# A change to a kernel

A Trainium2 kernel in Tile. Each change is traced through the code before it is run; then its result is given, and at the end why.

## The inputs

From the reference program:

~~~python
D_MODEL = 1024
BATCH = 1
SEQ = 1024
DEPTH = 1
N_GROUPS = 4
GROUP_WIDTH = D_MODEL // N_GROUPS
D_MIX = N_GROUPS * GROUP_WIDTH
CONV_KERNEL = 31
MLA_HEADS = 4
MLA_NOPE = 64
MLA_ROPE = 32
MLA_V = GROUP_WIDTH // MLA_HEADS
MLA_Q_RANK = 192
MLA_KV_RANK = 128
ROPE_BASE = 10000.0
ATTN_BLOCK = 128
POOL_WINDOWS = (2, 4, 8, 16)
POOL_CH = GROUP_WIDTH // len(POOL_WINDOWS)
GMLP_HEADS = 4
GMLP_HEAD_DIM = GROUP_WIDTH // GMLP_HEADS
GMLP_CHUNK = 128
D_FF = 4 * D_MODEL
NORM_EPS = 1e-6
D_CONV_IN = 2 * GROUP_WIDTH
D_MLA_IN = MLA_Q_RANK + MLA_KV_RANK + MLA_ROPE
D_POOL_IN = GROUP_WIDTH
D_GMLP_IN = 2 * GROUP_WIDTH
D_IN = D_CONV_IN + D_MLA_IN + D_POOL_IN + D_GMLP_IN
kernel_name = "hybrid_parallel_head_group_trunk"
_drawn_inputs = setup_inputs
def setup_inputs(seed: int = 0) -> dict:
    key = jax.random.key(seed)
    ks = jax.random.split(key, 24)
    def normal(k, shape, scale):
        return jax.random.normal(k, shape, jnp.float32) * scale
    def gain(k, shape):
        return 1.0 + normal(k, shape, 0.05)
    positions = (jnp.arange(SEQ, dtype=jnp.int32)[None, :]
                 + jax.random.randint(ks[1], (BATCH, 1), 0, 1024, dtype=jnp.int32))
    return {
        'x': normal(ks[0], (BATCH, SEQ, D_MODEL), 1.0),
        'positions': positions,
        'mix_norm_g': gain(ks[2], (DEPTH, D_MODEL)),
        'w_in': normal(ks[3], (DEPTH, D_MODEL, D_IN), D_MODEL ** -0.5),
        'conv_dw_w': normal(ks[4], (DEPTH, CONV_KERNEL, GROUP_WIDTH), CONV_KERNEL ** -0.5),
        'conv_dw_b': normal(ks[5], (DEPTH, GROUP_WIDTH), 0.02),
        'conv_ln_g': gain(ks[6], (DEPTH, GROUP_WIDTH)),
        'conv_ln_b': normal(ks[7], (DEPTH, GROUP_WIDTH), 0.02),
        'conv_pw_w': normal(ks[8], (DEPTH, GROUP_WIDTH, GROUP_WIDTH), GROUP_WIDTH ** -0.5),
        'mla_q_norm_g': gain(ks[9], (DEPTH, MLA_Q_RANK)),
        'mla_w_uq': normal(ks[10], (DEPTH, MLA_Q_RANK, MLA_HEADS * (MLA_NOPE + MLA_ROPE)), MLA_Q_RANK ** -0.5),
        'mla_kv_norm_g': gain(ks[11], (DEPTH, MLA_KV_RANK)),
        'mla_w_ukv': normal(ks[12], (DEPTH, MLA_KV_RANK, MLA_HEADS * (MLA_NOPE + MLA_V)), MLA_KV_RANK ** -0.5),
        'pool_w': normal(ks[13], (DEPTH, len(POOL_WINDOWS), POOL_CH, POOL_CH), POOL_CH ** -0.5),
        'pool_scale': gain(ks[14], (DEPTH, GROUP_WIDTH)),
        'gmlp_norm_g': gain(ks[15], (DEPTH, GROUP_WIDTH)),
        'gmlp_ws': normal(ks[16], (DEPTH, GMLP_HEADS, GMLP_CHUNK, GMLP_CHUNK), GMLP_CHUNK ** -0.5),
        'gmlp_bs': 1.0 + normal(ks[17], (DEPTH, GMLP_HEADS, GMLP_CHUNK), 0.1),
        'group_norm_g': gain(ks[18], (DEPTH, N_GROUPS, GROUP_WIDTH)),
        'w_out': normal(ks[19], (DEPTH, D_MIX, D_MODEL), D_MIX ** -0.5),
        'ffn_norm_g': gain(ks[20], (DEPTH, D_MODEL)),
        'w_ff1': normal(ks[21], (DEPTH, D_MODEL, D_FF), D_MODEL ** -0.5),
        'w_ff2': normal(ks[22], (DEPTH, D_FF, D_MODEL), D_FF ** -0.5),
        'final_norm_g': gain(ks[23], (D_MODEL,)),
    }
def setup_inputs(seed=0):
    import zlib
    import numpy as np
    out = dict(_drawn_inputs(seed))
    spreads = {}
    factors = {'conv_dw_b': 3.403,
     'conv_ln_b': 7.512,
     'mla_q_norm_g': 2.918,
     'pool_scale': 3.129,
     'gmlp_norm_g': 5.846}
    for name, (base, spread) in spreads.items():
        noise = np.random.default_rng([zlib.crc32(name.encode()), seed]).standard_normal(out[name].shape)
        drawn = base * np.exp(spread * noise) if base else spread * noise
        out[name] = __import__('jax').numpy.asarray(drawn.astype(out[name].dtype))
    for name, factor in factors.items():
        out[name] = (out[name] * factor).astype(out[name].dtype)
    return out
~~~

## The kernel

This version passes the check below. Parts that the changes do not touch are left out, as marked.

~~~python
import math
import numpy as np
import concourse.bass as bass
from concourse import mybir
F32 = mybir.dt.float32
F32R = mybir.dt.float32r
BF16 = mybir.dt.bfloat16
I32 = mybir.dt.int32
AF = mybir.ActivationFunctionType
ALU = mybir.AluOpType
AX = mybir.AxisListType
P = 128
NW = 5
NRAW = 2
NB = 8
NM = 2
NPT = 10
LIFT = 2000
T = 1024
NT = T // P
D = 1024
KD = D // P
FF = 4096
NFT = FF // P
GW = 256
CK = 31
NH = 4
EPS = 1e-6
NEG = -(2.0 ** 100)
QK_SCALE = 96 ** -0.5
WINDOWS = (2, 4, 8, 16)
TWO_PI = 2.0 * math.pi
# ... lines 33 to 35 left out
MAGIC = 1.5 * 2.0 ** 23
C_PS = 0
C_LNG = 2
C_LNB = 4
C_DWB = 6
C_QG0 = 8
C_G1 = 9
C_KVG = 10
C_GG = 11
C_BS = 19
C_INVF = 23
C_PHASE = 24
C_PHN = 25
C_SIGN = 26
C_INVW = 27
C_RC = 29
C_DWW = 61
C_MIXG = C_DWW + 2 * CK
C_FFNG = C_MIXG + KD
NCOL = C_FFNG + KD
def trunk_kernel(tc, a):
# ... lines 57 to 61 left out
    with (
        tc.tile_pool(name="sb", bufs=1) as sb,
        tc.tile_pool(name="ps", bufs=1, space=bass.MemoryType.PSUM) as ps,
    ):
        _trunk(tc, nc, act, dve, pool, pe, sb, ps, a)
def _trunk(tc, nc, act, dve, pool, pe, sb, ps, a):
    LO, HI = slice(0, 64), slice(64, 128)
    PASSES = ((0, 0), (0, 1), (1, 0))
    def const(shape, name, dt=F32):
        return sb.tile(shape, dt, tag=name, name=name)
    BUFS = {"A": 8, "B": NB, "O": 4, "P": 4, "K": 4, "V": 4, "Z": 4}
    def U(tag, name, shape, dt=F32):
        return sb.tile([P] + shape, dt, tag=tag, name=name, bufs=BUFS[tag])
    def pair(tag, name, shape):
        return [U(tag, name + "_h", shape, F32R), U(tag, name + "_l", shape, F32R)]
    def M(name, shape):
        return sb.tile([P] + shape, F32, tag="M", name=name, bufs=NM)
    def N(name):
        return sb.tile([P, 512], F32, tag="N", name=name, bufs=1)
    def small(n, name, bufs=2):
        return sb.tile([P, n], F32, tag=name, name=name, bufs=bufs)
    def X(name):
        return ps.tile([P, 1024], F32, tag="X", name=name, bufs=2)
    def W(name):
        return ps.tile([P, 512], F32, tag="W", name=name, bufs=2)
    def K(name):
        return ps.tile([P, 512], F32, tag="K", name=name, bufs=1)
    def O(name):
        return ps.tile([P, 512], F32, tag="O", name=name, bufs=1)
    def split(h, l, src):
        act.activation(h, src, AF.Copy)
        dve.tensor_sub(l, src, h.bitcast(F32))
    def split_scaled(h, l, src, col):
        act.activation(h, src, AF.Copy, scale=col)
        dve.scalar_tensor_tensor(l, src, col, h.bitcast(F32), ALU.mult, ALU.subtract)
    def load_raw(src, n, name):
        raw = sb.tile([P, 1024], F32, tag="raw", name=name, bufs=NRAW)
        nc.sync.dma_start(raw[:, :n], src)
        return raw
    def split_w(raw, n, name, col=None):
        w = sb.tile([P, 2, 1024], F32R, tag="w", name=name, bufs=NW)
        if col is None:
            split(w[:, 0, :n], w[:, 1, :n], raw[:, :n])
        else:
            split_scaled(w[:, 0, :n], w[:, 1, :n], raw[:, :n], col)
        return w
    def load_w(src, n, name, col=None):
        return split_w(load_raw(src, n, name + "_raw"), n, name, col)
    def mm3(out, lhs, rhs, start, stop):
        for i, (x, y) in enumerate(PASSES):
            pe.matmul(out, lhs(x), rhs(y), start=start and i == 0, stop=stop and i == 2)
    def power(out, ssq, n, name, scale, expo):
        ms = small(n, name + "_ms")
        pool.tensor_scalar(ms, ssq, scale, EPS, ALU.mult, ALU.add)
        pool.tensor_tensor(out, ms, expo[:, :n], ALU.pow)
    def rstd(ssq, n, name, scale=1.0):
        rs = small(n, name + "_rs")
        power(rs, ssq, n, name, scale, nhalf)
        return rs
    cols = const([P, NCOL], "cols")
    ident = const([P, P], "ident")
# ... lines 123 to 126 left out
    nhalf = const([P, 8], "nhalf")
# ... lines 128 to 141 left out
    xT = [[None] * 4, [None] * 4]
    xraw = {}
    def load_xT(hf, kk):
        xraw[hf, kk] = U("O", "xraw", [1024])
        nc.sync.dma_start(xraw[hf, kk], a["xT"][hf, kk])
    def split_xT(hf, kk):
        raw = xraw[hf, kk]
        xT[hf][kk] = pair("BA"[hf == 0], "xT%d%d" % (hf, kk), [2, 512])
        for j in range(2):
            split_scaled(xT[hf][kk][0][:, j, :], xT[hf][kk][1][:, j, :], raw[:, j * 512:(j + 1) * 512],
                         cols[:, C_MIXG + 2 * kk + j:C_MIXG + 2 * kk + j + 1])
    def xk(hf, k, y, lo=0, hi=512):
        return xT[hf][k // 2][y][:, k % 2, lo:hi]
    xin = []
    def load_x(t):
        xin.append(U("V", "xin", [D]))
        nc.sync.dma_start(xin[t], a["x"][t])
    def x_stats(hf, rb):
        for t in range(4 * hf, 4 * hf + 4):
            xi = xin[t]
            act.activation(xi, xi, AF.Square, accum_out=ssx[:, t:t + 1])
        sl = slice(4 * hf, 4 * hf + 4)
        power(rx[:, sl], ssx[:, sl], 4, "xs", 1.0 / D, nhalf)
        b = W("rbb")
        for j in range(4):
            pe.transpose(b[:, j * P:(j + 1) * P], rx[:, 4 * hf + j:4 * hf + j + 1].broadcast_to([P, P]), ident)
        act.activation(rb[:, hf * 512:(hf + 1) * 512], b, AF.Copy)
    def zmm(b, w, hf, ks=range(KD)):
        for k in ks:
            mm3(b, lambda x: w[:, x, k * P:(k + 1) * P], lambda y: xk(hf, k, y), k == 0, k == KD - 1)
    ycv = [None, None]
    acc = [None, None]
    def conv_gate(i, hf, b):
        sl = slice(hf * 512, (hf + 1) * 512)
        th = M("th", [512])
        dve.tensor_mul(th, b[:, 512:], rb[:, sl])
        dve.scalar_tensor_tensor(ycv[i][:, sl], b[:, 0:512], 0.5, rb[:, sl], ALU.mult, ALU.mult)
        act.activation(th, th, AF.Tanh, scale=0.5)
        dve.scalar_tensor_tensor(ycv[i][:, sl], th, 1.0, ycv[i][:, sl], ALU.add, ALU.mult)
    load_xT(0, 0)
    wraw = [load_raw(a["w_cm"][0], 1024, "wcm0_raw")]
    load_xT(0, 1)
    wraw.append(load_raw(a["w_cm"][1], 1024, "wcm1_raw"))
    load_xT(0, 2)
    load_xT(0, 3)
    split_xT(0, 0)
    wcm = [split_w(wraw[0], 1024, "wcm0")]
    split_xT(0, 1)
    wcm.append(split_w(wraw[1], 1024, "wcm1"))
    wraw.append(load_raw(a["w_cm"][2], 1024, "wcm2_raw"))
    wraw.append(load_raw(a["w_cm"][3], 1024, "wcm3_raw"))
    for t in range(4):
        load_x(t)
    for kk in range(4):
        load_xT(1, kk)
    for t in range(4, 8):
        load_x(t)
    split_xT(0, 2)
    split_xT(0, 3)
    b = X("zc")
    for k in range(KD):
        zmm(b[:, 0:512], wcm[0], 0, [k])
        zmm(b[:, 512:], wcm[1], 0, [k])
    for i in (2, 3):
        wcm.append(split_w(wraw[i], 1024, "wcm%d" % i))
    rb = U("P", "rb", [T])
    x_stats(0, rb)
    for kk in range(4):
        split_xT(1, kk)
    x_stats(1, rb)
    nc.scalar.dma_start(gmg, a["gm_g"].partition_broadcast(P))
    mload = load_raw(a["masks"], 384, "mload")
    act.activation(identb, ident, AF.Copy)
    act.activation(maskb, mload[:, 0:256], AF.Copy)
    act.activation(rmat, mload[:, 256:384], AF.Copy)
    dve.tensor_scalar(lnhalf, cols[:, C_LNG:C_LNG + 4], 0.5, None, ALU.mult)
    for i in range(2):
        ycv[i] = U("P", "ycv%d" % i, [T])
    conv_gate(0, 0, b)
    for i, hf in ((1, 0), (0, 1), (1, 1)):
        b = X("zc")
        zmm(b[:, 0:512], wcm[2 * i], hf)
        zmm(b[:, 512:], wcm[2 * i + 1], hf)
        conv_gate(i, hf, b)
    def tap0(i):
        acc[i] = U("K", "acc%d" % i, [T])
        act.activation(acc[i], ycv[i], AF.Identity, scale=cols[:, C_DWW + i * CK + CK - 1:C_DWW + i * CK + CK],
                       bias=cols[:, C_DWB + i:C_DWB + i + 1])
    tap0(0)
    tap0(1)
    def lag(i, k):
        return cols[:, C_DWW + i * CK + CK - 1 - k:C_DWW + i * CK + CK - k], ycv[i][:, :T - k], acc[i][:, k:]
    for k in range(1, NPT + 1):
        c, ya, aa = lag(1, k)
        tap = U("Z", "tap", [T])
        act.activation(tap[:, :T - k], ya, AF.Copy, scale=c)
        pool.tensor_tensor(aa, aa, tap[:, :T - k], ALU.add)
    def conv_taps():
        todo = [(0, k) for k in range(1, CK)]
        for j, k in enumerate(range(NPT + 1, CK)):
            todo.insert(2 * j + NPT + 1, (1, k))
        for i, k in todo:
            c, ya, aa = lag(i, k)
            dve.scalar_tensor_tensor(aa, ya, c, aa, ALU.mult, ALU.add)
    zp = [None, None]
    for i in range(2):
        w = load_w(a["w_cm"][4 + i], 1024, "wp%d" % i)
        b = X("zp")
        for hf in range(2):
            zmm(b[:, hf * 512:(hf + 1) * 512], w, hf)
        zp[i] = U("K", "zp%d" % i, [T])
        dve.tensor_mul(zp[i], b, rb)
    def addsh(dst, src, sh, rows):
        pool.tensor_tensor(dst[rows, sh:], src[rows, sh:], src[rows, :T - sh], ALU.add)
        pool.tensor_scalar(dst[rows, :sh], src[rows, :sh], 1.0, 0.0, ALU.mult, ALU.add)
# ... lines 257 to 262 left out
    ALL = slice(0, P)
# ... lines 264 to 275 left out
    CS = const([P, T], "CS")
# ... lines 277 to 288 left out
    act.activation(CS[HI, :], ang[HI, :], AF.Sin, scale=cols[HI, C_SIGN:C_SIGN + 1])
    def token_major(src, width, name, evac, after):
        w = [load_w(src[s], 2 * width, name + str(s)) for s in range(4)]
        for hf in range(2):
            for jp in range(2):
                b = X(name)
                for s in range(4):
                    for j in range(2):
                        lo = (2 * jp + j) * P
                        for kk in range(2):
                            k = 2 * s + kk
                            mm3(b[:, j * 512:j * 512 + width], lambda x: xk(hf, k, x, lo, lo + P),
                                lambda y: w[s][:, y, kk * width:(kk + 1) * width], k == 0, k == KD - 1)
                for j in range(2):
                    evac(hf, 2 * jp + j, b[:, j * 512:(j + 1) * 512])
            after(hf)
    ug, vg = [None, None], [None, None]
    def evac_gmlp(hf, j, b):
        t = 4 * hf + j
        if j == 0:
            ug[hf], vg[hf] = U("V", "ug%d" % hf, [4, GW]), U("V", "vg%d" % hf, [4, GW])
        ssq = small(1, "gssq")
        act.activation(ug[hf][:, j, :], b[:, 0:GW], AF.Copy, scale=rx[:, t:t + 1])
        act.activation(vg[hf][:, j, :], b[:, GW:2 * GW], AF.Copy, scale=rx[:, t:t + 1])
        act.activation(b[:, GW:2 * GW], b[:, GW:2 * GW], AF.Square, scale=rx[:, t:t + 1], accum_out=ssq)
        rs = rstd(ssq, 1, "gr", 1.0 / GW)
        v = vg[hf][:, j, :]
        dve.scalar_tensor_tensor(v, v, rs, gmg, ALU.mult, ALU.mult)
    zmla = [None] * 4
    def evac_mla(hf, j, b):
        t = 4 * hf + j
        if j % 2 == 0:
            zmla[t // 2] = U("Z", "zmla%d" % (t // 2), [2, 384])
        z = zmla[t // 2][:, j % 2, :]
        ssq = small(2, "mssq")
        act.activation(z[:, 0:352], b[:, 0:352], AF.Copy, scale=rx[:, t:t + 1])
        act.activation(b[:, 0:128], z[:, 0:128], AF.Square, scale=128 ** -0.5, accum_out=ssq[:, 0:1])
        act.activation(b[:, 128:320], z[:, 128:320], AF.Square, scale=192 ** -0.5, accum_out=ssq[:, 1:2])
        pool.tensor_scalar(z[:, 352:368], z[:, 336:352], 1.0, 0.0, ALU.mult, ALU.add)
        pool.tensor_scalar(z[:, 368:384], z[:, 320:336], 1.0, 0.0, ALU.mult, ALU.add)
        rs = rstd(ssq, 2, "mr")
        dve.tensor_scalar(z[:, 0:128], z[:, 0:128], rs[:, 0:1], None, ALU.mult)
        dve.tensor_scalar(z[:, 128:320], z[:, 128:320], rs[:, 1:2], None, ALU.mult)
    def load_wo(grp):
        return [load_w(a["w_out"][grp * 2 + ct], 1024, "wo%d_%d" % (grp, ct),
                       cols[:, C_GG + grp * 2 + ct:C_GG + grp * 2 + ct + 1]) for ct in range(2)]
    def col_rstd(b, ss, n, name):
        for j in range(n):
            pe.matmul(b[:, 2 * j:2 * j + 2], ss[:, j * P:(j + 1) * P], ones2, start=True, stop=True)
        ms = small(4, name + "_cm")
        dve.tensor_scalar(ms[:, :n], b[:, 0:2 * n].rearrange("p (n c) -> p n c", c=2)[:, :, 0],
                          1.0 / GW, EPS, ALU.mult, ALU.add)
        rs = small(4, name + "_cr")
        pool.tensor_tensor(rs[:, :n], ms[:, :n], nhalf[:, :n], ALU.pow)
        return rs
    def wo_tile(o, wo, hf, j):
        oT, rs = o
        t = 4 * hf + j
        b = X("wo")
        for n in range(2):
            for ct in range(2):
                mm3(b[:, n * 512:(n + 1) * 512], lambda x: oT[x][:, ct, j * P:(j + 1) * P],
                    lambda y: wo[ct][:, y, n * 512:(n + 1) * 512], ct == 0, ct == 1)
        dve.scalar_tensor_tensor(h[t], b, rs[:, j:j + 1], h[t], ALU.mult, ALU.add)
    def wo_half(o, wo, hf):
        for j in range(4):
            wo_tile(o, wo, hf, j)
    def gmlp_chain(hf, wst):
        vs = pair("O", "gv", [4, GW])
        split(vs[0], vs[1], vg[hf])
        og = ug[hf]
        for hp in range(2):
            b = W("gate")
            for j in range(2):
                hd = 2 * hp + j
                for i, (x, y) in enumerate(PASSES):
                    pe.matmul(b[:, j * GW:(j + 1) * GW], wst[:, x, hd * P:(hd + 1) * P],
                              vs[y][:, :, hd * 64:(hd + 1) * 64], start=i == 0, stop=i == 2)
            for j in range(2):
                hd = 2 * hp + j
                og_h = og[:, :, hd * 64:(hd + 1) * 64]
                dve.scalar_tensor_tensor(og_h, b[:, j * GW:(j + 1) * GW].rearrange("p (n c) -> p n c", n=4),
                                         cols[:, C_BS + hd:C_BS + hd + 1], og_h, ALU.add, ALU.mult)
        oT = pair("OP"[hf], "oTg", [2, 512])
        for ct in range(2):
            b = W("ogT")
            for j in range(4):
                pe.transpose(b[:, j * P:(j + 1) * P], og[:, j, ct * P:(ct + 1) * P], ident)
            split(oT[0][:, ct, :], oT[1][:, ct, :], b)
        ssq = small(4, "ogs")
        jk = M("ogj", [GW])
        for j in range(4):
            act.activation(jk, og[:, j, :], AF.Square, accum_out=ssq[:, j:j + 1])
        return oT, rstd(ssq, 4, "ogr", 1.0 / GW)
    def cm_tail(banks, scale_col, oT, name):
        ss = U("VP"[scale_col is None], "ss", [2, 512])
        for ct in range(2):
# ... lines 386 to 393 left out
        return col_rstd(W("ssqb"), ss[:, 0, :], 4, name)
    def pool_chain(hf, pw):
        sl = slice(hf * 512, (hf + 1) * 512)
        banks = []
        ys = pair("V", "py", [2, 512])
        for ct in range(2):
            split(ys[0][:, ct, :], ys[1][:, ct, :], zp[ct][:, sl])
            b = W("pw")
            mm3(b, lambda x: pw[:, x, ct * P:(ct + 1) * P], lambda y: ys[y][:, ct, :], True, True)
            banks.append(b)
        oT = pair("O", "oTp", [2, 512])
        return oT, cm_tail(banks, lambda ct: cols[:, C_PS + ct:C_PS + ct + 1], oT, "pr")
    us = [None, None]
    def conv_ln(u):
        hf = u // 2
# ... lines 409 to 418 left out
        rs = rstd(mv.rearrange("p (j c) -> p j c", c=2)[:, :, 1], 2, "lnr")
# ... lines 420 to 424 left out
        for ct in range(2):
# ... lines 426 to 429 left out
        for ct in range(2):
            act.activation(vh[:, ct, :], b[:, ct * GW:(ct + 1) * GW], AF.Identity, scale=lnhalf[:, ct:ct + 1],
                           bias=lnhalf[:, 2 + ct:3 + ct])
        th = M("th2", [2, GW])
# ... lines 434 to 437 left out
        sl = slice((u % 2) * GW, (u % 2 + 1) * GW)
        split(us[hf][0][:, :, sl], us[hf][1][:, :, sl], vh)
    def conv_out(hf, cw):
        banks = []
        for co in range(2):
            b = W("pwc")
            for ct in range(2):
                mm3(b, lambda x: cw[:, x, ct * GW + co * P:ct * GW + (co + 1) * P], lambda y: us[hf][y][:, ct, :],
                    ct == 0, ct == 1)
            banks.append(b)
        oT = pair("ZO"[hf], "oTc", [2, 512])
        return oT, cm_tail(banks, None, oT, "cr")
    def latent_T(hf):
        sl = slice(hf * 512, (hf + 1) * 512)
        for blk in (0, 2, 1):
            b = W("ctb")
            for j in range(4):
                t = 4 * hf + j
                pe.transpose(b[:, j * P:(j + 1) * P], zmla[t // 2][:, t % 2, blk * P:(blk + 1) * P], ident)
            c = U("B", "cT%d" % blk, [2, 512], F32R)
            if blk == 2:
                tl = N("tl")
                dve.scalar_tensor_tensor(tl, b, cols[:, C_G1:C_G1 + 1], CS[:, sl], ALU.mult, ALU.mult)
                split(c[:, 0], c[:, 1], tl)
            else:
                k = C_QG0 if blk == 1 else C_KVG
                split_scaled(c[:, 0], c[:, 1], b, cols[:, k:k + 1])
            cT[blk][hf] = c
    def load_ws():
        wsr = load_raw(a["ws"], 640, "wsr")
        ws3 = wsr[:, 0:512].rearrange("p (h i) -> p h i", h=4)
        dve.tensor_mul(ws3, ws3, wsr[:, 512:640].unsqueeze(1).broadcast_to([P, 4, P]))
        return small_w(wsr, 512, "P", "wst")
    def small_w(raw, n, tag, name):
        w = U(tag, name, [2, n], F32R)
        split(w[:, 0], w[:, 1], raw[:, :n])
        return w
    cT = [[None, None] for _ in range(3)]
    vt = [None, None]
    qT = {}
    def v_prep(tp, bk):
        b = bk("vb")
        for j in range(2):
            t = 2 * tp + j
            mm3(b[:, j * GW:(j + 1) * GW], lambda x: cT[0][t // 4][:, x, (t % 4) * P:(t % 4 + 1) * P],
                lambda y: wkv[:, y, 512:768], True, True)
        if vt[tp // 2] is None:
            vt[tp // 2] = pair("V", "vt%d" % (tp // 2), [4, GW])
        sl = slice((tp % 2) * 2, (tp % 2) * 2 + 2)
        split(vt[tp // 2][0][:, sl, :], vt[tp // 2][1][:, sl, :], b.rearrange("p (j c) -> p j c", j=2))
    kb = [[None] * NH, [None]]
    def kr_prep(hf, bk):
        b = bk("krb")
        for y in range(2):
            pe.matmul(b, rmat, cT[2][hf][:, y], start=y == 0, stop=y == 1)
        kb_new(hf, 0)
        t0 = kb[hf][0]
        split(t0[HI, 0], t0[HI, 1], b[HI, :])
    def kb_new(hf, i):
        kb[hf][i] = U("BK"[hf == 0], "kb%d%d" % (hf, i), [2, 512], F32R)
        if hf == 0 and i > 0:
            pool.tensor_scalar(kb[hf][i][HI], kb[hf][0][HI].bitcast(F32), 1.0, 0.0, ALU.mult, ALU.add)
    def k_prep(hd, hf, bk):
        i = hd % len(kb[hf])
        if kb[hf][i] is None:
            kb_new(hf, i)
        t = kb[hf][i]
        b = bk("kb")
        mm3(b, lambda x: wkv[:, x, hd * P:(hd + 1) * P], lambda y: cT[0][hf][:, y], True, True)
        split(t[LO, 0], t[LO, 1], b[LO, :])
    def q_prep(hd, hf, bk):
        b = bk("qb")
        for kt in range(2):
            mm3(b, lambda x: wq[:, x, kt * 512 + hd * P:kt * 512 + (hd + 1) * P], lambda y: cT[1 + kt][hf][:, y],
                kt == 0, kt == 1)
        q = U("B", "qT", [2, 512], F32R)
        tq = N("tq")
        dve.scalar_tensor_tensor(tq, b, QK_SCALE, CS[:, hf * 512:(hf + 1) * 512], ALU.mult, ALU.mult)
        split(q[:, 0], q[:, 1], tq)
        qT[hd, hf] = q
    def score_mm(sb_, hd, qp, s):
        q = qT[hd, qp // 2]
        ncol = (2 * qp + 2) * P
        qo = ((2 * qp + s) % 4) * P
        for c0 in range(0, ncol, 512):
            c1 = min(ncol, c0 + 512)
            kt = kb[0][hd] if c0 == 0 else kb[1][0]
            last = c1 == ncol
            for i, (x, y) in enumerate(PASSES):
                pe.matmul(sb_[:, c0:c1], q[:, x, qo:qo + P], kt[:, y, 0:c1 - c0], start=i == 0,
                          stop=(i == 2 and not last))
            if last:
                pe.matmul(sb_[:, ncol - (2 - s) * P:ncol], identb, maskb[:, :(2 - s) * P], start=False, stop=True)
    def scores(hd, qp):
        ncol = (2 * qp + 2) * P
        pts = []
# ... lines 534 to 558 left out
    oA = [[None, None], [None, None]]
    ssA = [None]
    def attend(hd, qp, pts):
        nk = 2 * qp + 2
        hf, pr, row = qp // 2, hd // 2, slice((hd % 2) * 64, (hd % 2) * 64 + 64)
        ob = O("ob")
        for kp in range(nk // 2):
            b = W("ptb")
            for j in range(2):
                kt = 2 * kp + j
                for s in range(2):
                    pe.transpose(b[:, j * 256 + s * P:j * 256 + (s + 1) * P], pts[s][:, kt * P:(kt + 1) * P], ident)
            PT = U("Z", "PT", [2, 512], F32R)
            split(PT[:, 0, :], PT[:, 1, :], b)
            for j in range(2):
                kt = 2 * kp + j
                mm3(ob[:, :256], lambda x: vt[kt // 4][x][:, kt % 4, pr * P:(pr + 1) * P],
                    lambda y: PT[:, y, j * 256:(j + 1) * 256], kt == 0, kt == nk - 1)
        if ssA[0] is None:
            ssA[0] = U("Z", "ssA", [T])
        if oA[hf][pr] is None:
            oA[hf][pr] = U("O", "oA%d%d" % (hf, pr), [2, 512], F32R)
        o = oA[hf][pr][:, :, (qp % 2) * 256:(qp % 2 + 1) * 256]
        ss = ssA[0][:, qp * 256:(qp + 1) * 256]
        split(o[row, 0], o[row, 1], ob[row, :256])
        if pr == 0:
            act.activation(ss[row, :], ob[row, :256], AF.Square)
        else:
            sq = M("sq", [256])
            act.activation(sq[row, :], ob[row, :256], AF.Square)
            dve.tensor_add(ss[row, :], ss[row, :], sq[row, :])
    def project_attention(qp, wo):
        rs = col_rstd(K("ssA"), ssA[0][:, qp * 256:(qp + 1) * 256], 2, "ar")
        for j in range(2):
            t = 2 * qp + j
            lo = (t % 4) * P
            b = X("woa")
            for n in range(2):
                for ct in range(2):
                    mm3(b[:, n * 512:(n + 1) * 512], lambda x: oA[qp // 2][ct][:, x, lo:lo + P],
                        lambda y: wo[ct][:, y, n * 512:(n + 1) * 512], ct == 0, ct == 1)
            dve.scalar_tensor_tensor(h[t], b, rs[:, j:j + 1], h[t], ALU.mult, ALU.add)
    def h_stats(t):
        for n in range(2):
            jk = M("hjunk", [512])
            act.activation(jk, h[t][:, n * 512:(n + 1) * 512], AF.Square, accum_out=ssh[:, n * NT + t:n * NT + t + 1])
    HF = (0, 1)
    NC = NFT // 2
    hnT = [[None] * 4, [None] * 4]
    def hn_T(hf, kk):
        b = X("htb")
        for i in range(2):
            for j in range(4):
                pe.transpose(b[:, i * 512 + j * P:i * 512 + (j + 1) * P],
                             h[4 * hf + j][:, (2 * kk + i) * P:(2 * kk + i + 1) * P], ident)
        hnT[hf][kk] = pair(("BBBK", "VVKO")[hf][kk], "hnT", [2, 512])
        for i in range(2):
            split_scaled(hnT[hf][kk][0][:, i, :], hnT[hf][kk][1][:, i, :], b[:, i * 512:(i + 1) * 512],
                         cols[:, C_FFNG + 2 * kk + i:C_FFNG + 2 * kk + i + 1])
    def load_w1(c):
        return [load_w(a["w_ff1"][2 * c + i], 1024, "w1") for i in range(2)]
    def ff1(c, ws, hf, bank=None):
        b = X("ff1") if bank is None else None
        f = None
        for i in range(2):
            bi = b[:, i * 512:(i + 1) * 512] if bank is None else bank("ff1")
            for k in range(KD):
                mm3(bi, lambda x: ws[i][:, x, k * P:(k + 1) * P],
                    lambda y: hnT[hf][k // 2][y][:, k % 2, :], k == 0, k == KD - 1)
            if bank is None and i == 0:
                continue
            if f is None:
                f = pair("PZ"[hf] if c or hf else "O", "f", [2, 512])
            sl = slice(0, 2) if bank is None else slice(i, i + 1)
            src = b if bank is None else bi
            r = U("B", "r", [2, 512])[:, sl]
            act.activation(r, src.rearrange("p (i t) -> p i t", t=512), AF.Relu)
            act.activation(f[0][:, sl], r, AF.Square)
            dve.tensor_mul(r, r, r)
            dve.tensor_sub(f[1][:, sl], r, f[0][:, sl].bitcast(F32))
        return f
    def ff2(c, f):
        w2 = [load_w(a["w_ff2"][2 * c + i], 1024, "w2") for i in range(2)]
        for m, t in enumerate(range(NT)):
            hf, off = t // 4, (t % 4) * P
            if m % 2 == 0:
                b = X("ff2")
                banks = [b[:, 0:512], b[:, 512:1024]]
            elif m % 4 == 1:
                banks = [W("ff2w"), W("ff2w")]
            else:
                banks = [K("ff2k"), O("ff2o")]
            for n in range(2):
                for i in range(2):
                    mm3(banks[n], lambda x: f[hf][x][:, i, off:off + P], lambda y: w2[i][:, y, n * 512:(n + 1) * 512],
                        i == 0, i == 1)
                if m % 2:
                    hs = h[t][:, n * 512:(n + 1) * 512]
                    dve.scalar_tensor_tensor(hs, banks[n], r2[:, t:t + 1], hs, ALU.mult, ALU.add)
            if m % 2 == 0:
                dve.scalar_tensor_tensor(h[t], b, r2[:, t:t + 1], h[t], ALU.mult, ALU.add)
            if c == NC - 1:
                final(t)
    def final(t):
        jk = U("O", "fjunk", [D])
        ssq = small(1, "fssq")
        act.activation(jk, h[t], AF.Square, accum_out=ssq)
        rs = rstd(ssq, 1, "fr", 1.0 / D)
        dve.scalar_tensor_tensor(h[t], h[t], rs, fgain, ALU.mult, ALU.mult)
        nc.sync.dma_start(a["out"][t], h[t])
    g, p, c_ = [], [], []
    wst = load_ws()
    pw = small_w(load_raw(a["pool_w"], 256, "pw_raw"), 256, "P", "pw")
    token_major(a["w_gm"], 512, "zgm", evac_gmlp, lambda hf: g.append(gmlp_chain(hf, wst)))
    token_major(a["w_ml"], 352, "zml", evac_mla, lambda hf: None)
    wo3 = load_wo(3)
    wo = load_wo(2)
    conv_taps()
    h = []
    for t in range(NT):
        h.append(U("A", "h%d" % t, [D]))
        nc.sync.dma_start(h[t], a["x"][t])
    first = tc.high_priority(offset=LIFT)
    with first:
        p.append(pool_chain(0, pw))
        latent_T(0)
        conv_ln(0)
        conv_ln(1)
        p.append(pool_chain(1, pw))
        latent_T(1)
        conv_ln(2)
        conv_ln(3)
    wo_half(g[0], wo3, 0)
    wkv = load_w(a["w_ukv"], 768, "wkv")
    wo_half(g[1], wo3, 1)
    wq = load_w(a["w_uq"], 1024, "wq")
    wo_half(p[0], wo, 0)
    with tc.high_priority(offset=LIFT):
        kr_prep(0, W)
        k_prep(0, 0, K)
        cw = small_w(load_raw(a["conv_pw"], 512, "cw_raw"), 512, "K", "cw")
        c_.append(conv_out(0, cw))
        kr_prep(1, W)
        k_prep(0, 1, K)
        q_prep(0, 1, W)
        c_.append(conv_out(1, cw))
        for tp in (2, 3, 0, 1):
            v_prep(tp, (K, W)[tp % 2])
    steps = [(hd, qp) for hd in range(NH) for qp in ((3, 2, 1, 0) if hd < 3 else (1, 0, 3, 2))]
    prep = {0: [(0, 0)], 1: [(1, 1)], 4: [(1, 0)], 5: [(2, 1)], 8: [(2, 0)], 9: [(3, 0)], 11: [(3, 1)]}
    pend = scores(*steps[0])
    wo_half(p[1], wo, 1)
    for hd in range(1, NH):
        k_prep(hd, 0, K)
    wo = load_wo(0)
    wo_half(c_[0], wo, 0)
    for i, (hd, qp) in enumerate(steps):
        for ph, pf in prep.get(i, ()):
            if pf:
                k_prep(ph, 1, K)
            q_prep(ph, pf, K)
        if i + 1 < len(steps):
            nxt = scores(*steps[i + 1])
        if i < 4:
            wo_tile(c_[1], wo, 1, i)
        if i == 6:
            woa = load_wo(1)
        if i == 12:
            w1 = load_w1(0)
        attend(hd, qp, pend)
        pend = nxt
        if i == 13:
            project_attention(1, woa)
        if i == 14:
            project_attention(0, woa)
            for kk in range(4):
                hn_T(0, kk)
            project_attention(3, woa)
    f0 = ff1(0, w1, 0)
    project_attention(2, woa)
    for kk in range(4):
        hn_T(1, kk)
    w1n = load_w1(1)
    f1 = ff1(1, w1n, 0, W)
    for t in range(NT):
        h_stats(t)
    msh = small(8, "msh")
    pool.tensor_tensor(msh, ssh[:, 0:NT], ssh[:, NT:2 * NT], ALU.add)
    power(r2, msh, NT, "r2", 1.0 / D, neg1)
    prev = [f0, ff1(0, w1, 1)]
    fgain = U("O", "gain_fin", [D])
    nc.sync.dma_start(fgain, a["fin_g"].partition_broadcast(P))
    for c in range(1, NC):
        if c == 1:
            cur = [f1, ff1(c, w1n, 1)]
        else:
            w1 = load_w1(c)
            cur = [None, None]
            for hf in HF:
                cur[hf] = ff1(c, w1, hf)
        ff2(c - 1, prev)
        prev = cur
    ff2(NC - 1, prev)
def _layout(i):
    f = {k: np.asarray(v) for k, v in i.items()}
    c = np.ascontiguousarray
    w_in = f["w_in"][0]
    def slab(w):
        k, n = w.shape
        return w.reshape(k // P, P, n).transpose(1, 0, 2)
    def cmt(lo):
        return slab(w_in[:, lo:lo + P]).reshape(P, KD * P)
    o = {}
# ... lines 772 to 798 left out
    pw = np.zeros((P, 2, P), np.float32)
    for g in range(4):
        lo = (g % 2) * 64
# ... lines 802 to 807 left out
    cols = np.zeros((P, NCOL), np.float32)
    def put(c0, v):
        v = np.asarray(v, np.float32).reshape(-1, P).T
        cols[:, c0:c0 + v.shape[1]] = v
# ... lines 812 to 824 left out
    cols[64:, C_INVF] = np.tile(inv, 4)
# ... lines 826 to 839 left out
def kernel(**inputs):
# ... lines 841 to 847 left out
    for name, v in arrays.items():
        feeds["in_" + name] = v
        aps[name] = nc.dram_tensor("in_" + name, v.shape, mybir.dt.from_np(v.dtype), kind="ExternalInput").ap()
    aps["out"] = nc.dram_tensor("out_0", (NT, P, D), F32, kind="ExternalOutput").ap()
# ... lines 852 to 856 left out
~~~

## The check

Each version is built for the chip and then run in the instruction-level simulator with its race detector on. The run must end, and the outputs must be finite and agree with the reference within bounds. A version can fail by a data race, a semaphore race, a deadlock, NaN or inf, wrong values, a read of memory that it has not written, or a refusal by the build. The simulator fills memory that was never written with NaN and refuses most reads of bytes that still belong to an earlier tile. Tile gives a tile its slot at its first write; tiles of one tag take their slots in the order in which the code first writes them, while other ready work may be reordered; a deadlock over slots is found when the kernel is built.

## Change 1, to the kernel above

~~~diff
--- before.py
+++ after.py
@@ -14,7 +14,7 @@
 NRAW = 2
 NB = 8
 NM = 2
-NPT = 10
+NPT = (12, 12)
 LIFT = 2000
 T = 1024
 NT = T // P
@@ -171,37 +171,44 @@
             mm3(b, lambda x: w[:, x, k * P:(k + 1) * P], lambda y: xk(hf, k, y), k == 0, k == KD - 1)
     ycv = [None, None]
     acc = [None, None]
-    def conv_gate(i, hf, b):
+    def conv_gate(i, hf, ba, bg):
         sl = slice(hf * 512, (hf + 1) * 512)
         th = M("th", [512])
-        dve.tensor_mul(th, b[:, 512:], rb[:, sl])
-        dve.scalar_tensor_tensor(ycv[i][:, sl], b[:, 0:512], 0.5, rb[:, sl], ALU.mult, ALU.mult)
+        dve.tensor_mul(th, bg, rb[:, sl])
+        dve.scalar_tensor_tensor(ycv[i][:, sl], ba, 0.5, rb[:, sl], ALU.mult, ALU.mult)
         act.activation(th, th, AF.Tanh, scale=0.5)
         dve.scalar_tensor_tensor(ycv[i][:, sl], th, 1.0, ycv[i][:, sl], ALU.add, ALU.mult)
-    load_xT(0, 0)
-    wraw = [load_raw(a["w_cm"][0], 1024, "wcm0_raw")]
-    load_xT(0, 1)
-    wraw.append(load_raw(a["w_cm"][1], 1024, "wcm1_raw"))
-    load_xT(0, 2)
-    load_xT(0, 3)
-    split_xT(0, 0)
-    wcm = [split_w(wraw[0], 1024, "wcm0")]
-    split_xT(0, 1)
-    wcm.append(split_w(wraw[1], 1024, "wcm1"))
-    wraw.append(load_raw(a["w_cm"][2], 1024, "wcm2_raw"))
-    wraw.append(load_raw(a["w_cm"][3], 1024, "wcm3_raw"))
+    wraw, wcm = [], []
+    for i in range(2):
+        wraw.append(sb.tile([P, 1024], F32, tag="raw", name="wcm%d_raw" % i, bufs=NRAW))
+        wcm.append(sb.tile([P, 2, 1024], F32R, tag="w", name="wcm%d" % i, bufs=NW))
+    for kk in range(4):
+        xraw[0, kk] = U("O", "xraw", [1024])
+        for j in range(2):
+            nc.sync.dma_start(xraw[0, kk][:, j * 512:(j + 1) * 512], a["xT"][0, kk][:, j * 512:(j + 1) * 512])
+            sl = slice(kk * 256, (kk + 1) * 256)
+            nc.sync.dma_start(wraw[j][:, sl], a["w_cm"][j][:, sl])
+    b = X("zc")
+    for kk in range(4):
+        sl = slice(kk * 256, (kk + 1) * 256)
+        xT[0][kk] = pair("A", "xT0%d" % kk, [2, 512])
+        for j in range(2):
+            split_scaled(xT[0][kk][0][:, j, :], xT[0][kk][1][:, j, :], xraw[0, kk][:, j * 512:(j + 1) * 512],
+                         cols[:, C_MIXG + 2 * kk + j:C_MIXG + 2 * kk + j + 1])
+            split(wcm[j][:, 0, sl], wcm[j][:, 1, sl], wraw[j][:, sl])
+        for k in (2 * kk, 2 * kk + 1):
+            for j in range(2):
+                zmm(b[:, j * 512:(j + 1) * 512], wcm[j], 0, [k])
+    wraw.append(U("K", "wcm2_raw", [1024]))
+    nc.sync.dma_start(wraw[2], a["w_cm"][2])
+    wraw.append(U("K", "wcm3_raw", [1024]))
+    nc.sync.dma_start(wraw[3], a["w_cm"][3])
     for t in range(4):
         load_x(t)
     for kk in range(4):
         load_xT(1, kk)
     for t in range(4, 8):
         load_x(t)
-    split_xT(0, 2)
-    split_xT(0, 3)
-    b = X("zc")
-    for k in range(KD):
-        zmm(b[:, 0:512], wcm[0], 0, [k])
-        zmm(b[:, 512:], wcm[1], 0, [k])
     for i in (2, 3):
         wcm.append(split_w(wraw[i], 1024, "wcm%d" % i))
     rb = U("P", "rb", [T])
@@ -217,32 +224,42 @@
     dve.tensor_scalar(lnhalf, cols[:, C_LNG:C_LNG + 4], 0.5, None, ALU.mult)
     for i in range(2):
         ycv[i] = U("P", "ycv%d" % i, [T])
-    conv_gate(0, 0, b)
+    conv_gate(0, 0, b[:, 0:512], b[:, 512:])
     for i, hf in ((1, 0), (0, 1), (1, 1)):
-        b = X("zc")
-        zmm(b[:, 0:512], wcm[2 * i], hf)
-        zmm(b[:, 512:], wcm[2 * i + 1], hf)
-        conv_gate(i, hf, b)
-    def tap0(i):
-        acc[i] = U("K", "acc%d" % i, [T])
-        act.activation(acc[i], ycv[i], AF.Identity, scale=cols[:, C_DWW + i * CK + CK - 1:C_DWW + i * CK + CK],
-                       bias=cols[:, C_DWB + i:C_DWB + i + 1])
-    tap0(0)
-    tap0(1)
-    def lag(i, k):
-        return cols[:, C_DWW + i * CK + CK - 1 - k:C_DWW + i * CK + CK - k], ycv[i][:, :T - k], acc[i][:, k:]
-    for k in range(1, NPT + 1):
-        c, ya, aa = lag(1, k)
-        tap = U("Z", "tap", [T])
-        act.activation(tap[:, :T - k], ya, AF.Copy, scale=c)
-        pool.tensor_tensor(aa, aa, tap[:, :T - k], ALU.add)
-    def conv_taps():
+        if (i, hf) == (0, 1):
+            ba, bg = K("zc"), O("zc")
+        else:
+            b = X("zc")
+            ba, bg = b[:, 0:512], b[:, 512:]
+        zmm(ba, wcm[2 * i], hf)
+        zmm(bg, wcm[2 * i + 1], hf)
+        conv_gate(i, hf, ba, bg)
+    def tap0(i, hf):
+        if hf == 0:
+            acc[i] = U("K", "acc%d" % i, [T])
+        sl = slice(hf * 512, (hf + 1) * 512)
+        act.activation(acc[i][:, sl], ycv[i][:, sl], AF.Identity,
+                       scale=cols[:, C_DWW + i * CK + CK - 1:C_DWW + i * CK + CK], bias=cols[:, C_DWB + i:C_DWB + i + 1])
+    def lag(i, k, hf):
+        lo, hi = max(k, hf * 512), (hf + 1) * 512
+        return cols[:, C_DWW + i * CK + CK - 1 - k:C_DWW + i * CK + CK - k], ycv[i][:, lo - k:hi - k], acc[i][:, lo:hi]
+    def pool_taps(hf, n):
+        for k in range(1, n + 1):
+            c, ya, aa = lag(1, k, hf)
+            tap = U("Z", "tap", [512])[:, :ya.shape[1]]
+            act.activation(tap, ya, AF.Copy, scale=c)
+            pool.tensor_tensor(aa, aa, tap, ALU.add)
+    def conv_taps(hf, n):
         todo = [(0, k) for k in range(1, CK)]
-        for j, k in enumerate(range(NPT + 1, CK)):
-            todo.insert(2 * j + NPT + 1, (1, k))
+        for j, k in enumerate(range(n + 1, CK)):
+            todo.insert(2 * j + n + 1, (1, k))
         for i, k in todo:
-            c, ya, aa = lag(i, k)
+            c, ya, aa = lag(i, k, hf)
             dve.scalar_tensor_tensor(aa, ya, c, aa, ALU.mult, ALU.add)
+    for hf in range(2):
+        tap0(0, hf)
+        tap0(1, hf)
+        pool_taps(hf, NPT[hf])
     zp = [None, None]
     for i in range(2):
         w = load_w(a["w_cm"][4 + i], 1024, "wp%d" % i)
@@ -318,20 +335,27 @@
     def evac_mla(hf, j, b):
         t = 4 * hf + j
         if j % 2 == 0:
-            zmla[t // 2] = U("Z", "zmla%d" % (t // 2), [2, 384])
-        z = zmla[t // 2][:, j % 2, :]
+            zmla[t // 2] = U("Z", "zmla%d" % (t // 2), [T])
+        zt = zmla[t // 2]
+        z, jk = zt[:, (j % 2) * 384:(j % 2 + 1) * 384], zt[:, 768:]
         ssq = small(2, "mssq")
         act.activation(z[:, 0:352], b[:, 0:352], AF.Copy, scale=rx[:, t:t + 1])
-        act.activation(b[:, 0:128], z[:, 0:128], AF.Square, scale=128 ** -0.5, accum_out=ssq[:, 0:1])
-        act.activation(b[:, 128:320], z[:, 128:320], AF.Square, scale=192 ** -0.5, accum_out=ssq[:, 1:2])
+        act.activation(jk[:, 0:128], z[:, 0:128], AF.Square, scale=128 ** -0.5, accum_out=ssq[:, 0:1])
+        act.activation(jk[:, 0:192], z[:, 128:320], AF.Square, scale=192 ** -0.5, accum_out=ssq[:, 1:2])
         pool.tensor_scalar(z[:, 352:368], z[:, 336:352], 1.0, 0.0, ALU.mult, ALU.add)
         pool.tensor_scalar(z[:, 368:384], z[:, 320:336], 1.0, 0.0, ALU.mult, ALU.add)
         rs = rstd(ssq, 2, "mr")
         dve.tensor_scalar(z[:, 0:128], z[:, 0:128], rs[:, 0:1], None, ALU.mult)
         dve.tensor_scalar(z[:, 128:320], z[:, 128:320], rs[:, 1:2], None, ALU.mult)
-    def load_wo(grp):
-        return [load_w(a["w_out"][grp * 2 + ct], 1024, "wo%d_%d" % (grp, ct),
-                       cols[:, C_GG + grp * 2 + ct:C_GG + grp * 2 + ct + 1]) for ct in range(2)]
+    wo = {}
+    outs = {}
+    h = [None] * NT
+    def load_wo(grp, ct):
+        wo[grp, ct] = load_w(a["w_out"][grp * 2 + ct], 1024, "wo%d_%d" % (grp, ct),
+                             cols[:, C_GG + grp * 2 + ct:C_GG + grp * 2 + ct + 1])
+    def load_h(t):
+        h[t] = U("A", "h%d" % t, [D])
+        nc.sync.dma_start(h[t], a["x"][t])
     def col_rstd(b, ss, n, name):
         for j in range(n):
             pe.matmul(b[:, 2 * j:2 * j + 2], ss[:, j * P:(j + 1) * P], ones2, start=True, stop=True)
@@ -341,18 +365,16 @@
         rs = small(4, name + "_cr")
         pool.tensor_tensor(rs[:, :n], ms[:, :n], nhalf[:, :n], ALU.pow)
         return rs
-    def wo_tile(o, wo, hf, j):
-        oT, rs = o
-        t = 4 * hf + j
-        b = X("wo")
+    def wo_acc(oT, rs, grp, t, name):
+        b = X(name)
         for n in range(2):
             for ct in range(2):
-                mm3(b[:, n * 512:(n + 1) * 512], lambda x: oT[x][:, ct, j * P:(j + 1) * P],
-                    lambda y: wo[ct][:, y, n * 512:(n + 1) * 512], ct == 0, ct == 1)
-        dve.scalar_tensor_tensor(h[t], b, rs[:, j:j + 1], h[t], ALU.mult, ALU.add)
-    def wo_half(o, wo, hf):
-        for j in range(4):
-            wo_tile(o, wo, hf, j)
+                mm3(b[:, n * 512:(n + 1) * 512], lambda x: oT(ct, x, (t % 4) * P),
+                    lambda y: wo[grp, ct][:, y, n * 512:(n + 1) * 512], ct == 0, ct == 1)
+        dve.scalar_tensor_tensor(h[t], b, rs, h[t], ALU.mult, ALU.add)
+    def wo_tile(grp, hf, j):
+        oT, rs = outs[grp, hf]
+        wo_acc(lambda ct, x, lo: oT[x][:, ct, lo:lo + P], rs[:, j:j + 1], grp, 4 * hf + j, "wo")
     def gmlp_chain(hf, wst):
         vs = pair("O", "gv", [4, GW])
         split(vs[0], vs[1], vg[hf])
@@ -453,7 +475,7 @@
             b = W("ctb")
             for j in range(4):
                 t = 4 * hf + j
-                pe.transpose(b[:, j * P:(j + 1) * P], zmla[t // 2][:, t % 2, blk * P:(blk + 1) * P], ident)
+                pe.transpose(b[:, j * P:(j + 1) * P], zmla[t // 2][:, (t % 2) * 384 + blk * P:(t % 2) * 384 + (blk + 1) * P], ident)
             c = U("B", "cT%d" % blk, [2, 512], F32R)
             if blk == 2:
                 tl = N("tl")
@@ -485,7 +507,7 @@
             vt[tp // 2] = pair("V", "vt%d" % (tp // 2), [4, GW])
         sl = slice((tp % 2) * 2, (tp % 2) * 2 + 2)
         split(vt[tp // 2][0][:, sl, :], vt[tp // 2][1][:, sl, :], b.rearrange("p (j c) -> p j c", j=2))
-    kb = [[None] * NH, [None]]
+    kb = [[None] * NH, [None] * 2]
     def kr_prep(hf, bk):
         b = bk("krb")
         for y in range(2):
@@ -495,7 +517,7 @@
         split(t0[HI, 0], t0[HI, 1], b[HI, :])
     def kb_new(hf, i):
         kb[hf][i] = U("BK"[hf == 0], "kb%d%d" % (hf, i), [2, 512], F32R)
-        if hf == 0 and i > 0:
+        if i > 0:
             pool.tensor_scalar(kb[hf][i][HI], kb[hf][0][HI].bitcast(F32), 1.0, 0.0, ALU.mult, ALU.add)
     def k_prep(hd, hf, bk):
         i = hd % len(kb[hf])
@@ -587,17 +609,12 @@
             sq = M("sq", [256])
             act.activation(sq[row, :], ob[row, :256], AF.Square)
             dve.tensor_add(ss[row, :], ss[row, :], sq[row, :])
-    def project_attention(qp, wo):
-        rs = col_rstd(K("ssA"), ssA[0][:, qp * 256:(qp + 1) * 256], 2, "ar")
-        for j in range(2):
-            t = 2 * qp + j
-            lo = (t % 4) * P
-            b = X("woa")
-            for n in range(2):
-                for ct in range(2):
-                    mm3(b[:, n * 512:(n + 1) * 512], lambda x: oA[qp // 2][ct][:, x, lo:lo + P],
-                        lambda y: wo[ct][:, y, n * 512:(n + 1) * 512], ct == 0, ct == 1)
-            dve.scalar_tensor_tensor(h[t], b, rs[:, j:j + 1], h[t], ALU.mult, ALU.add)
+    rsA = {}
+    def att_rstd(qp):
+        rsA[qp] = col_rstd(K("ssA"), ssA[0][:, qp * 256:(qp + 1) * 256], 2, "ar")
+    def att_tile(t):
+        qp, o = t // 2, oA[t // 4]
+        wo_acc(lambda ct, x, lo: o[ct][:, x, lo:lo + P], rsA[qp][:, t % 2:t % 2 + 1], 1, t, "woa")
     def h_stats(t):
         for n in range(2):
             jk = M("hjunk", [512])
@@ -657,7 +674,7 @@
                     dve.scalar_tensor_tensor(hs, banks[n], r2[:, t:t + 1], hs, ALU.mult, ALU.add)
             if m % 2 == 0:
                 dve.scalar_tensor_tensor(h[t], b, r2[:, t:t + 1], h[t], ALU.mult, ALU.add)
-            if c == NC - 1:
+            if c == NC - 1 and t < NT - 1:
                 final(t)
     def final(t):
         jk = U("O", "fjunk", [D])
@@ -666,96 +683,172 @@
         rs = rstd(ssq, 1, "fr", 1.0 / D)
         dve.scalar_tensor_tensor(h[t], h[t], rs, fgain, ALU.mult, ALU.mult)
         nc.sync.dma_start(a["out"][t], h[t])
-    g, p, c_ = [], [], []
     wst = load_ws()
     pw = small_w(load_raw(a["pool_w"], 256, "pw_raw"), 256, "P", "pw")
-    token_major(a["w_gm"], 512, "zgm", evac_gmlp, lambda hf: g.append(gmlp_chain(hf, wst)))
+    def gmlp(hf):
+        outs[3, hf] = gmlp_chain(hf, wst)
+    token_major(a["w_gm"], 512, "zgm", evac_gmlp, gmlp)
     token_major(a["w_ml"], 352, "zml", evac_mla, lambda hf: None)
-    wo3 = load_wo(3)
-    wo = load_wo(2)
-    conv_taps()
-    h = []
-    for t in range(NT):
-        h.append(U("A", "h%d" % t, [D]))
-        nc.sync.dma_start(h[t], a["x"][t])
-    first = tc.high_priority(offset=LIFT)
-    with first:
-        p.append(pool_chain(0, pw))
+    pts = {}
+    w1 = {}
+    f = {}
+    load_wo(3, 0)
+    load_wo(3, 1)
+    load_wo(2, 0)
+    load_wo(2, 1)
+    conv_taps(0, NPT[0])
+    conv_taps(1, NPT[1])
+    load_h(0)
+    load_h(1)
+    load_h(2)
+    load_h(3)
+    load_h(4)
+    load_h(5)
+    load_h(6)
+    load_h(7)
+    with tc.high_priority(offset=2000):
+        outs[2, 0] = pool_chain(0, pw)
         latent_T(0)
         conv_ln(0)
         conv_ln(1)
-        p.append(pool_chain(1, pw))
+        outs[2, 1] = pool_chain(1, pw)
         latent_T(1)
         conv_ln(2)
         conv_ln(3)
-    wo_half(g[0], wo3, 0)
+    wo_tile(3, 0, 0)
+    wo_tile(3, 0, 1)
+    wo_tile(3, 0, 2)
+    wo_tile(3, 0, 3)
     wkv = load_w(a["w_ukv"], 768, "wkv")
-    wo_half(g[1], wo3, 1)
+    wo_tile(3, 1, 0)
+    wo_tile(3, 1, 1)
+    wo_tile(3, 1, 2)
+    wo_tile(3, 1, 3)
     wq = load_w(a["w_uq"], 1024, "wq")
-    wo_half(p[0], wo, 0)
-    with tc.high_priority(offset=LIFT):
+    wo_tile(2, 0, 0)
+    wo_tile(2, 0, 1)
+    wo_tile(2, 0, 2)
+    wo_tile(2, 0, 3)
+    with tc.high_priority(offset=2000):
         kr_prep(0, W)
         k_prep(0, 0, K)
         cw = small_w(load_raw(a["conv_pw"], 512, "cw_raw"), 512, "K", "cw")
-        c_.append(conv_out(0, cw))
-        kr_prep(1, W)
-        k_prep(0, 1, K)
-        q_prep(0, 1, W)
-        c_.append(conv_out(1, cw))
-        for tp in (2, 3, 0, 1):
-            v_prep(tp, (K, W)[tp % 2])
-    steps = [(hd, qp) for hd in range(NH) for qp in ((3, 2, 1, 0) if hd < 3 else (1, 0, 3, 2))]
-    prep = {0: [(0, 0)], 1: [(1, 1)], 4: [(1, 0)], 5: [(2, 1)], 8: [(2, 0)], 9: [(3, 0)], 11: [(3, 1)]}
-    pend = scores(*steps[0])
-    wo_half(p[1], wo, 1)
-    for hd in range(1, NH):
-        k_prep(hd, 0, K)
-    wo = load_wo(0)
-    wo_half(c_[0], wo, 0)
-    for i, (hd, qp) in enumerate(steps):
-        for ph, pf in prep.get(i, ()):
-            if pf:
-                k_prep(ph, 1, K)
-            q_prep(ph, pf, K)
-        if i + 1 < len(steps):
-            nxt = scores(*steps[i + 1])
-        if i < 4:
-            wo_tile(c_[1], wo, 1, i)
-        if i == 6:
-            woa = load_wo(1)
-        if i == 12:
-            w1 = load_w1(0)
-        attend(hd, qp, pend)
-        pend = nxt
-        if i == 13:
-            project_attention(1, woa)
-        if i == 14:
-            project_attention(0, woa)
-            for kk in range(4):
-                hn_T(0, kk)
-            project_attention(3, woa)
-    f0 = ff1(0, w1, 0)
-    project_attention(2, woa)
-    for kk in range(4):
-        hn_T(1, kk)
-    w1n = load_w1(1)
-    f1 = ff1(1, w1n, 0, W)
-    for t in range(NT):
-        h_stats(t)
+        outs[0, 0] = conv_out(0, cw)
+        q_prep(0, 0, W)
+        v_prep(0, W)
+        v_prep(1, K)
+        outs[0, 1] = conv_out(1, cw)
+    wo_tile(2, 1, 0)
+    wo_tile(2, 1, 1)
+    wo_tile(2, 1, 2)
+    wo_tile(2, 1, 3)
+    load_wo(0, 0)
+    load_wo(0, 1)
+    pts[0, 1] = scores(0, 1)
+    k_prep(1, 0, K)
+    q_prep(1, 0, K)
+    pts[0, 0] = scores(0, 0)
+    wo_tile(0, 0, 0)
+    attend(0, 1, pts[0, 1])
+    pts[1, 1] = scores(1, 1)
+    wo_tile(0, 0, 1)
+    attend(0, 0, pts[0, 0])
+    k_prep(2, 0, K)
+    q_prep(2, 0, K)
+    pts[1, 0] = scores(1, 0)
+    wo_tile(0, 0, 2)
+    attend(1, 1, pts[1, 1])
+    pts[2, 1] = scores(2, 1)
+    wo_tile(0, 0, 3)
+    attend(1, 0, pts[1, 0])
+    k_prep(3, 0, K)
+    q_prep(3, 0, K)
+    pts[2, 0] = scores(2, 0)
+    wo_tile(0, 1, 0)
+    attend(2, 1, pts[2, 1])
+    pts[3, 1] = scores(3, 1)
+    wo_tile(0, 1, 1)
+    attend(2, 0, pts[2, 0])
+    kr_prep(1, K)
+    v_prep(2, W)
+    v_prep(3, K)
+    k_prep(0, 1, K)
+    q_prep(0, 1, K)
+    pts[3, 0] = scores(3, 0)
+    wo_tile(0, 1, 2)
+    load_wo(1, 0)
+    load_wo(1, 1)
+    attend(3, 1, pts[3, 1])
+    pts[0, 3] = scores(0, 3)
+    wo_tile(0, 1, 3)
+    attend(3, 0, pts[3, 0])
+    pts[0, 2] = scores(0, 2)
+    attend(0, 3, pts[0, 3])
+    k_prep(1, 1, K)
+    q_prep(1, 1, K)
+    pts[1, 3] = scores(1, 3)
+    attend(0, 2, pts[0, 2])
+    att_rstd(1)
+    att_tile(2)
+    att_tile(3)
+    pts[1, 2] = scores(1, 2)
+    attend(1, 3, pts[1, 3])
+    k_prep(2, 1, K)
+    q_prep(2, 1, K)
+    pts[2, 3] = scores(2, 3)
+    w1[0] = load_w1(0)
+    attend(1, 2, pts[1, 2])
+    att_rstd(0)
+    att_tile(0)
+    att_tile(1)
+    pts[2, 2] = scores(2, 2)
+    attend(2, 3, pts[2, 3])
+    hn_T(0, 0)
+    k_prep(3, 1, K)
+    q_prep(3, 1, K)
+    pts[3, 3] = scores(3, 3)
+    attend(2, 2, pts[2, 2])
+    hn_T(0, 1)
+    pts[3, 2] = scores(3, 2)
+    attend(3, 3, pts[3, 3])
+    hn_T(0, 2)
+    att_rstd(3)
+    att_tile(6)
+    att_tile(7)
+    attend(3, 2, pts[3, 2])
+    hn_T(0, 3)
+    att_rstd(2)
+    att_tile(4)
+    att_tile(5)
+    hn_T(1, 0)
+    hn_T(1, 1)
+    hn_T(1, 2)
+    hn_T(1, 3)
+    f[0] = ff1(0, w1[0], 0, W)
+    w1[1] = load_w1(1)
+    f[1] = ff1(1, w1[1], 0, W)
+    h_stats(0)
+    h_stats(1)
+    h_stats(2)
+    h_stats(3)
+    h_stats(4)
+    h_stats(5)
+    h_stats(6)
+    h_stats(7)
     msh = small(8, "msh")
     pool.tensor_tensor(msh, ssh[:, 0:NT], ssh[:, NT:2 * NT], ALU.add)
     power(r2, msh, NT, "r2", 1.0 / D, neg1)
-    prev = [f0, ff1(0, w1, 1)]
+    prev = [f[0], ff1(0, w1[0], 1)]
     fgain = U("O", "gain_fin", [D])
     nc.sync.dma_start(fgain, a["fin_g"].partition_broadcast(P))
     for c in range(1, NC):
         if c == 1:
-            cur = [f1, ff1(c, w1n, 1)]
+            cur = [f[1], ff1(c, w1[1], 1)]
         else:
-            w1 = load_w1(c)
+            w1c = load_w1(c)
             cur = [None, None]
             for hf in HF:
-                cur[hf] = ff1(c, w1, hf)
+                cur[hf] = ff1(c, w1c, hf)
         ff2(c - 1, prev)
         prev = cur
     ff2(NC - 1, prev)
~~~

### Trace

1. The diff, hunk by hunk:
 - `NPT` becomes `(12, 12)`, one count per half.
 - The opening loads are cut into pieces. `wcm2_raw` and `wcm3_raw` move from tag "raw" to tag "K". `conv_gate` takes two operands, and step (0,1) uses PSUM tags K and O.
 - The convolution taps are cut into halves of 512 columns.
 - `zmla` becomes `[T]` with a junk area from 768.
 - `wo`, `outs` and `h` become tables; `wo_acc` is shared by `wo_tile` and `att_tile`.
 - `kb[1]` has two entries.
 - `ff2` calls `final(t)` only for `t < NT - 1`.
 - The schedule is written out: half 0 of attention, then half 1.

2. Opening loads. For kk=0, j=0: `xraw` columns 0:512 and `wraw[0]` columns 0:256 are loaded. The splits then read `xraw` j*512 and `wraw[j][:, 0:256]`. At k=0 and k=1, `zmm` reads `wcm[j][:, x, 0:256]`. At kk=3, columns 768:1024 serve k=6 and 7. Each bank of `b` starts at k=0 and stops at k=7, and the two groups lie in separate 2 KiB banks, so neither start clears the other's bits, by the zero region rule of the Trainium skill's "PSUM — Partial Sum Buffer". All bytes have a writer.

3. Tag K early, 4 slots: `wcm2_raw`, `wcm3_raw`, `acc0`, `acc1`, then `zp0`, `zp1`. The last two take the raw slots, which free after `split_w` for i=2 and 3; those come before `zp` and need nothing from it. For (0,1), `K("zc")` and `O("zc")` each give 512 fp32, one bank, read by DVE in `conv_gate`. That closes.

4. Taps. In `lag`, k=1, hf=0: `ycv[0:511]` into `acc[1:512]`. With k=30: `ycv[0:482]` into `acc[30:512]`. With hf=1, k=30: `ycv[482:994]` into `acc[512:1024]`. Together these cover the former range exactly. `tap` is cut to `ya.shape[1]`, so ACT fills all that Pool reads, both in SBUF. With n=12, the list has 30 entries plus 18 inserts: k=13..30 on DVE and 1..12 on Pool, none twice. `tap0` writes each half before its taps.

5. `zmla`: the two z areas are 0:384 and 384:768; junk takes 768:896 and 768:960, within 1024. `latent_T` reads `(t % 2) * 384 + blk * P`, at most up to 768. The columns 352:384 are written by Pool. No gap.

6. Is there a slot cycle in tag B (8 slots)? `"BK"[hf == 0]` gives K for half 0 and B for half 1. Six `cT` tiles plus `qT` (0,0) and (1,0) make 8. `qT` (2,0) waits for (0,0), whose readers `scores(0, 1)` and `scores(0, 0)` are written earlier. `qT` (3,0) waits for (1,0), likewise. After `q_prep(3, 0, K)` the half 0 `cT` tiles free, giving room for `kb10`, `qT` (0,1), `kb11` and on. At `hn_T(0, 0)` three `cT`, two `kb` and the pair make 7, and `qT` (3,1) is the eighth. `hn_T(0, 1)` then follows the release of three `cT`, and `hn_T(0, 2)` follows `scores(3, 2)`. It closes.

7. Tag K later: `kb00`, `cw`, `kb01`, `kb02`, then `kb03` in the slot of `cw` after `conv_out(1, cw)`. `hn_T(0, 3)` comes after `scores(3, 2)`, the last reader. For `kb[1]`, head 2 rewrites the LO rows of entry 0 after the reads by `scores(0, 3)` and `scores(0, 2)`; Tile's tracked dependencies hold it back. The HI rows of entry 1 are copied by Pool from entry 0 in SBUF.

8. Tag O: `oA00` and `oA01` take the slots of `oTp` half 1 after `wo_tile(2, 1, 3)`; `oA10` and `oA11` take those of `oTc` half 1 after `wo_tile(0, 1, 3)`. `hnT13` then takes the slots freed by `att_tile(0)` to `att_tile(3)`, and `f[0]` those freed by tiles 4 to 7. `fgain` waits for `f[0]` to end in `ff2(0, ...)`, which does not need `fgain`. Tag Z: `oTc` half 0 holds two slots until `wo_tile(0, 0, 3)`; `ssA` takes one, and PT rotates in the last.

9. Tag w (5 slots): with `wkv`, `wq` and two `wo[0]` held, `wo[1, 1]` waits for `wo_tile(0, 1, 3)`, which is written later but needs no new w slot. The second tile of `w1[0]` waits for `wkv` or for others freed by `k_prep(3, 1, K)` or `q_prep(3, 1, K)`, which do not need it. No cycle.

10. Attention data. `attend(0, 1)` reads `vt[0]` tiles 0..3, from `v_prep(0, W)` and `v_prep(1, K)`. `attend(0, 3)` also reads `vt[1]`, filled by `v_prep(2, W)` and `v_prep(3, K)`. For each qp, heads 0 and 1 write `ss` before heads 2 and 3 add. `att_rstd(1)` follows `attend(3, 1)`, and `att_rstd(2)` follows `attend(3, 2)`. At most two `pts` sets are alive, as with `pend` and `nxt`; their tag lies in the left-out part of `scores`.

11. Output: who writes `a["out"][7]`? The only store is `nc.sync.dma_start(a["out"][t], h[t])` in `final`, and its only call is under `if c == NC - 1 and t < NT - 1`. NT is 8, so c=15 runs t=0..6 and for t=7 the condition is 7 < 7, false. After the loop comes `ff2(NC - 1, prev)` and then `def _layout`; no other `final(7)` stands there. The body of `_trunk` after `ff2` has no left-out line.

12. Consequence: `h[7]` gets its last residual but never the final norm, and output rows 896 to 1023 are never stored. `aps["out"]` is a fresh ExternalOutput, and no printed line fills it. By the check's terms, memory never written holds NaN, so one eighth of the output would be NaN. No instruction in the kernel reads those bytes, so a refused read is the lesser possibility; were the buffer zeroed instead, the values would be wrong.

13. Weighing: the slot orders, tap ranges and PSUM groups close. The missing store of tile 7 is certain on every schedule. The forecast is that the build and the run end, and the output check then meets NaN in the last 128 rows.

Verdict before the run: it produces NaN or inf (chance of passing: 3 in 100).

### Result

The version produced NaN or inf.

~~~text
output 0 (1, 1024, 1024): relative error nan (under 2e-2 is asked for); farthest at (0, 896, 0): nan for 0.22752611339092255; 131072 of 1048576 elements are not finite
~~~

## Trying a fix

Steps 11 and 12 found this fault. The 131072 elements that are not finite are 128 rows of 1024, and the farthest, (0, 896, 0), is the first element of tile 7, which the condition `t < NT - 1` keeps from `final` and its store.

~~~diff
--- before.py
+++ after.py
@@ -675,5 +675,5 @@
             if m % 2 == 0:
                 dve.scalar_tensor_tensor(h[t], b, r2[:, t:t + 1], h[t], ALU.mult, ALU.add)
-            if c == NC - 1 and t < NT - 1:
+            if c == NC - 1:
                 final(t)
     def final(t):
~~~

With the bound gone, `final(7)` normalises and stores `h[7]` like the other seven tiles. All 131072 bad elements are accounted for by that tile. The added call takes one more `fjunk` in tag O, whose slot an earlier `fjunk` frees, and one `fssq`; `fgain` stays held until this last reader. Tile 7 was never compared, so a fault limited to it could still show, but its path is shared with tile 6. Chance of passing: 95 in 100.

The patched version gave wrong values.

~~~text
output 0 (1, 1024, 1024): relative error 1.464e-01 (under 2e-2 is asked for); farthest at (0, 831, 125): 0.19715946912765503 for -1.6467781066894531
~~~

### A second try, on top of the first

The first fault is gone: no element is NaN now, so the comparison reaches finite values and a second fault shows. Row 831 lies in tile 6, whose queries, qp 3, also attend keys from 512 on. The change gave `kb[1]` two entries, so `k_prep(1, 1, K)` and `k_prep(3, 1, K)` write entry 1 by `i = hd % len(kb[hf])`. But `score_mm` still takes `kb[1][0]` for every head. `scores(1, 3)` and `scores(1, 2)` therefore multiply head 1 queries by head 0 keys, and head 3 meets head 2 keys; only rows from 512 on are affected directly. The read has to use the index of the write. Returning `kb[1]` to one entry would also agree, but would undo the change. The other printed uses of entry 0 concern the shared HI rows and are right.

~~~diff
--- before.py
+++ after.py
@@ -544,5 +544,5 @@
         for c0 in range(0, ncol, 512):
             c1 = min(ncol, c0 + 512)
-            kt = kb[0][hd] if c0 == 0 else kb[1][0]
+            kt = kb[0][hd] if c0 == 0 else kb[1][hd % 2]
             last = c1 == ncol
             for i, (x, y) in enumerate(PASSES):
~~~

Each head now reads the entry its own `k_prep` filled, and each entry is rewritten only after both scores of its former head. `kb11` now lives until `scores(3, 2)`. Tag B still closes: three `cT`, two `kb`, one `hnT` pair and `qT` make 8, and the third pair waits only for scores written before it. A further wrong value hidden under this one is the remaining risk. Chance of passing: 92 in 100.

The patched version passed the check.

The run confirms both mends together; the patched version was not run on a chip. Each cures its fault, and the two-entry `kb[1]` stays; the bound on `final` is given up. The second mend was not tested with the first one absent. One phrase of the first forecast is false: tile 7 does not share the whole path of tile 6. In `ff2` it takes `banks = [K("ff2k"), O("ff2o")]`, as tile 3 does, while tile 6 takes `X("ff2")`.

## Why change 1 failed

Two rules from the code decide the case. An output row exists only if some line stores it; before the change the plain `if c == NC - 1:` reached every tile. A buffer with several entries must be read by the index under which it was written; before the change `kb[1]` had one entry, so the fixed read `kb[1][0]` named the entry that every head wrote.

A chip would be harmed by the missing store too: the code stores nothing there, so those rows would hold whatever the buffer held before, perhaps not NaN (not run).

The trace in hindsight. The forecast for the change was right. Steps 11 and 12 decided it, and the result settles step 12's doubt: the unwritten output shows as NaN in the check, not as a refused read.

Step 7 left a question unasked: which entry of `kb[1]` does `score_mm` read for each head? It followed the writes and the release of the entries, not the index of the read. The NaN hid that fault in the first run. Step 10 said the tag of `pts` lies in left-out lines of `scores`; the finding of the missing store did not rest on it.

To carry over. When a change narrows the condition around a kernel's only call that stores an output tile, list every output index and find the store that still writes it, the last index included. When it gives a buffer more entries, compare the index of every read with that of the write.
